# A change to a kernel

A Trainium2 kernel in raw Bass. Each change is traced through the code before it is run; then its result is given, and at the end why.

## The inputs

From the reference program:

~~~python
D_MODEL = 1024
BATCH = 1
SEQ = 512
DEPTH = 1
HEAD_DIM = 64
Q_BLOCK = 128
NSA_Q_HEADS = 8
NSA_KV_GROUPS = 2
NSA_HPG = NSA_Q_HEADS // NSA_KV_GROUPS
CMP_BLOCK = 32
CMP_STRIDE = 16
CMP_HIDDEN = 4 * HEAD_DIM
SLC_BLOCK = 64
N_SELECT = 16
N_LOCAL_FORCED = 2
WIN = 512
DIL_PATTERNS = ((128, 1), (512, 4), (2048, 16))
DIL_HPG = 4
DIL_HEADS = DIL_HPG * len(DIL_PATTERNS)
REL_BUCKETS = 32
REL_MAX_DIST = 2048
N_HEADS_TOTAL = NSA_Q_HEADS + DIL_HEADS
D_FF = 2816
EPS = 1e-6
NEG = -1e30
BIG = 1e30
NSA_Q_W = NSA_Q_HEADS * HEAD_DIM
NSA_KV_W = NSA_KV_GROUPS * HEAD_DIM
DIL_W = DIL_HEADS * HEAD_DIM
PROJ_WIDTHS = (NSA_Q_W, NSA_KV_W, NSA_KV_W, NSA_KV_W, NSA_KV_W, NSA_KV_W, NSA_KV_W,
               3 * NSA_Q_HEADS, DIL_W, DIL_W, DIL_W, D_MODEL, D_MODEL)
PROJ_WIDTH = sum(PROJ_WIDTHS)
BRANCH_A_W = NSA_Q_W
BRANCH_B_W = DIL_HPG * HEAD_DIM
kernel_name = "hybrid_nsa_dilated_macaron_block"
_drawn_inputs = setup_inputs
def setup_inputs(seed: int = 0) -> dict:
    key = jax.random.key(seed)
    ks = jax.random.split(key, 24)
    def w(k, shape, fan_in):
        return jax.random.normal(k, shape, jnp.float32) * fan_in ** -0.5
    def gain(k):
        return 1.0 + 0.05 * jax.random.normal(k, (DEPTH, D_MODEL), jnp.float32)
    L = DEPTH
    return {
        "x": jax.random.normal(ks[0], (BATCH, SEQ, D_MODEL), jnp.float32),
        "ffn1_norm_pre": gain(ks[1]),
        "ffn1_w_gu": w(ks[2], (L, D_MODEL, 2 * D_FF), D_MODEL),
        "ffn1_w_down": w(ks[3], (L, D_FF, D_MODEL), D_FF),
        "ffn1_norm_post": gain(ks[4]),
        "mix_norm_pre": gain(ks[5]),
        "w_in": w(ks[6], (L, D_MODEL, PROJ_WIDTH), D_MODEL),
        "cmp_pos_k": 0.1 * jax.random.normal(ks[7], (L, CMP_BLOCK, HEAD_DIM), jnp.float32),
        "cmp_w1_k": w(ks[8], (L, CMP_BLOCK * HEAD_DIM, CMP_HIDDEN), CMP_BLOCK * HEAD_DIM),
        "cmp_w2_k": w(ks[9], (L, CMP_HIDDEN, HEAD_DIM), CMP_HIDDEN),
        "cmp_pos_v": 0.1 * jax.random.normal(ks[10], (L, CMP_BLOCK, HEAD_DIM), jnp.float32),
        "cmp_w1_v": w(ks[11], (L, CMP_BLOCK * HEAD_DIM, CMP_HIDDEN), CMP_BLOCK * HEAD_DIM),
        "cmp_w2_v": w(ks[12], (L, CMP_HIDDEN, HEAD_DIM), CMP_HIDDEN),
        "w_branch_nsa": w(ks[13], (L, BRANCH_A_W, D_MODEL), BRANCH_A_W),
        "w_branch_dil": w(ks[14], (L, BRANCH_B_W, D_MODEL), BRANCH_B_W),
        "w_out": w(ks[15], (L, D_MODEL, D_MODEL), D_MODEL),
        "mix_norm_post": gain(ks[16]),
        "ffn2_norm_pre": gain(ks[17]),
        "ffn2_w_gu": w(ks[18], (L, D_MODEL, 2 * D_FF), D_MODEL),
        "ffn2_w_down": w(ks[19], (L, D_FF, D_MODEL), D_FF),
        "ffn2_norm_post": gain(ks[20]),
        "rel_bias": 0.1 * jax.random.normal(ks[21], (REL_BUCKETS, N_HEADS_TOTAL), jnp.float32),
    }
def setup_inputs(seed=0):
    import zlib
    import numpy as np
    out = dict(_drawn_inputs(seed))
    spreads = {}
    factors = {'cmp_pos_k': 5.941, 'ffn2_norm_post': 3.745}
    for name, (base, spread) in spreads.items():
        noise = np.random.default_rng([zlib.crc32(name.encode()), seed]).standard_normal(out[name].shape)
        drawn = base * np.exp(spread * noise) if base else spread * noise
        out[name] = __import__('jax').numpy.asarray(drawn.astype(out[name].dtype))
    for name, factor in factors.items():
        out[name] = (out[name] * factor).astype(out[name].dtype)
    return out
~~~

## The kernel

This version passes the check below. Parts that the changes do not touch are left out, as marked.

~~~python
import math
import concourse.bass as bass
import numpy as np
from concourse import mybir
F32 = mybir.dt.float32
F32R = mybir.dt.float32r
ALU = mybir.AluOpType
ACT = mybir.ActivationFunctionType
AX_X = mybir.AxisListType.X
P = 128
S, D, F = 512, 1024, 2816
NT = S // P
KD = D // P
KF = F // P
HD = 64
NSA_H, NSA_G, HPG = 8, 2, 4
DIL_H, SLOTS = 12, 4
CB, CS = 32, 16
NCMP = (S - CB) // CS + 1
CPAD = 32
# ... lines 21 to 33 left out
DIL_KEYS = 2 * P
# ... lines 35 to 51 left out
NPROJ, NV, NCOMP = 10, 4, 4
MIX = PROJ + NPROJ
GATE = MIX + NV + NCOMP
# ... lines 55 to 60 left out
PAIR_PROJ = UP
PAIR_GATE = PAIR_PROJ + NV
# ... lines 63 to 69 left out
def bucket_table():
# ... lines 71 to 76 left out
    d0 = DIL_KEYS - 1 - np.arange(D0_W)
# ... lines 78 to 82 left out
    keep[D2_AT:TAB_W] = d1 % 4 == 0
    keep &= dist >= 0
    out = np.zeros((BUCKETS + 1, TAB_W), np.float32)
    out[bucket(dist), i] = keep
# ... lines 87 to 109 stand in the diff
    DIL, CMP, NSA = units()
    NDU, NNU = len(DIL), len(NSA)
    N0 = NDU + NT
    K = 1024
# ... lines 114 to 116 left out
    def at(name, offset, shape, dt=F32):
        return nc.alloc_sbuf_tensor_at(name, [P] + shape, dt, offset=base + offset)
# ... lines 119 to 124 left out
    R = 96 * K
    Y = R + 88 * K
    SM = Y + 16 * K
# ... lines 128 to 142 left out
    qn = at("qn", R, [4, S])
# ... lines 144 to 149 left out
    bias_cT = at("bias_cT", R + 64 * K, [NSA_G, S])
    o_dil = at("o_dil", R + 68 * K, [3, 4, SLOTS, HD])
    s_sb = at("s_sb", R + 80 * K, [2, S])
    p_sb = at("p_sb", R + 84 * K, [2, S])
    pT_sb = at("pT_sb", R + 88 * K, [2, S])
    y_nsa = at("y_nsa", R + 92 * K, [NT, NSA_H, HD])
    wg_raw = at("wg_raw", R + 68 * K, [KD, 24])
    wg_hi = at("wg_hi", R + 68 * K + 768, [KD, 24], F32R)
    wg_lo = at("wg_lo", R + 69 * K + 512, [KD, 24], F32R)
    w2k = at("w2k", R + 70 * K + 256, [2, 2, HD])
    w2v = at("w2v", R + 71 * K + 256, [2, HD])
    vb_hi = at("vb_hi", R + 72 * K, [16, 64], F32R)
    vb_lo = at("vb_lo", R + 76 * K, [16, 64], F32R)
    blk = at("blk", R + 80 * K, [16, 64])
    kb_hi = at("kb_hi", R + 84 * K, [16, 64], F32R)
# ... lines 165 to 171 stand in the diff
    f_nsa = at("f_nsa", R + 102 * K + 512, [2, 8])
    f_c = at("f_c", R + 102 * K + 640, [NT, 8])
    nm_c = at("nm_c", R + 102 * K + 768, [2, 8])
    den_c = at("den_c", R + 102 * K + 832, [8])
    st_p = at("st_p", R + 103 * K, [4, 4, SLOTS])
# ... lines 177 to 181 left out
    o_tmp = at("o_tmp", R + 32 * K, [2, S])
    sig = at("sig", R + 16 * K, [2 * KD, S])
# ... lines 184 to 197 left out
    rb = at("rb", SM, [S])
    hid_k = at("hid_k", R + 88 * K, [2, 64])
    hid_v = at("hid_v", SM + 2 * K, [2, NSA_G, HPG, CPAD])
    ident = small("ident", [P])
# ... lines 202 to 208 left out
    stat_m = small("stat_m", [16])
    stat_d = small("stat_d", [16])
# ... lines 211 to 216 left out
    kc_pad = small("kc_pad", [2 * NSA_G, CPAD])
    ps = nc.alloc_psum_tensor("ps", [P, 8, S], F32)
# ... lines 219 to 226 left out
    sem = lambda name: nc.alloc_semaphore(name)
# ... lines 228 to 231 left out
    hi_ready, lo_ready, w_used = sem("hi_ready"), sem("lo_ready"), sem("w_used")
# ... lines 233 to 237 left out
    act_read, dve_read = sem("act_read"), sem("dve_read")
# ... lines 239 to 242 left out
    xhi_ready, xlo_ready, gates_scaled, gn_scaled, rstd_s_done = (
        sem("xhi_ready"), sem("xlo_ready"), sem("gates_scaled"), sem("gn_scaled"), sem("rstd_s_done"))
    rstd_s_ready = sem("rstd_s_ready")
    oT_done, out_stored = sem("oT_done"), sem("out_stored")
    biases_loaded, bias_n_loaded, cmp_loaded = sem("biases_loaded"), sem("bias_n_loaded"), sem("cmp_loaded")
    wg_loaded, wg_hi_ready, wg_lo_ready = sem("wg_loaded"), sem("wg_hi_ready"), sem("wg_lo_ready")
    gn_done, gates_ready = sem("gn_done"), sem("gates_ready")
    pairs_loaded, blk_ready, bhi_ready, blo_ready = [sem("pair_k_loaded"), sem("pair_v_loaded")], sem("blk_ready"), sem("bhi_ready"), sem("blo_ready")
    hid_ready, c2_done, kc_ready = sem("hid_ready"), sem("c2_done"), sem("kc_ready")
    hidT_done, hidT_ready, g_row_ready, gT_done = sem("hidT_done"), sem("hidT_ready"), sem("g_row_ready"), sem("gT_done")
    s_done, s_biased, p_ready, pT_done, pT_ready, o_read = (
        sem("s_done"), sem("s_biased"), sem("p_ready"), sem("pT_done"), sem("pT_ready"), sem("o_read"))
    yc_ready = sem("yc_ready")
    stats_stored, stats_loaded, e_in, e_ready, c_ready, c_stored, c_loaded = (
        sem("stats_stored"), sem("stats_loaded"), sem("e_in"), sem("e_ready"), sem("c_ready"), sem("c_stored"), sem("c_loaded"))
    w2_loaded = sem("w2_loaded")
    cT_gains = sem("gains_transposed")
    gains_ready = sem("gains_ready")
    o_nsa_read = sem("o_nsa_read")
    pv_done = sem("pv_done")
    odil_scaled, ydT_done, yd_summed, ydhi_ready, ydlo_ready = (
        sem("odil_scaled"), sem("ydT_done"), sem("yd_summed"), sem("ydhi_ready"), sem("ydlo_ready"))
    y_nsa_ready, ynT_done, ynhi_ready, ynlo_ready = sem("y_nsa_ready"), sem("ynT_done"), sem("ynhi_ready"), sem("ynlo_ready")
# ... lines 266 to 269 left out
    heads2 = lambda ap: ap.rearrange("p (a b) -> p a b", b=HD)
    by_k = lambda ap: ap.rearrange("(k p) c -> p k c", p=P)
    MODES = ((0, 0), (0, 1), (1, 0))
    ring = (ring_hi, ring_lo)
    xn = (xn_hi, xn_lo)
    hT = (hT_hi, hT_lo)
    def stat_dil(row):
        _, j, t, _ = row
        g, slot = j // SLOTS, j % SLOTS
# ... lines 279 to 291 stand in the diff
            to = dst[:, c % 2, :].rearrange("p (k h g d) -> p k h g d", h=2, g=2, d=HD)[:, :, h]
            of = ring_raw[:, c % 2, :].rearrange("p (k g h d) -> p k g h d", h=2, g=2, d=HD)[:, :, :, h]
            out.append((to, of))
        return out
# ... lines 296 to 313 left out
    ALL = DIL + CMP + NSA
    NU = len(ALL)
    block = nc.Block()
    with block:
        @block.sync
        def _(sp):
            for t in range(NT):
                sp.dma_start(x_tok[:, t, :], x[t * P:t * P + P, :]).then_inc(x_loaded[t], 16)
            def load(i, c, first, second):
                if not (isinstance(i, int) and 2 * i + c < 2):
                    sp.wait_ge(lo_ready, 2 * i + (c - 1))
# ... lines 325 to 465 left out
        def _(act):
# ... lines 467 to 563 left out
            for i in range(NPROJ):
# ... lines 565 to 570 left out
                if i in (6, 8):
                    act.wait_ge(blk_ready, 2 if i == 6 else 4)
                    act.activation((kb_hi if i == 6 else vb_hi)[:, :, :], blk[:, :, :], ACT.Copy).then_inc(bhi_ready, 1)
            for i in range(NV):
# ... lines 575 to 582 left out
                e.then_inc(act_read, 1)
                act.wait_ge(w_used, n + 2)
                hi_halves(n + 3)
                if i % 2:
                    act.activation(hid_row[0:64, i // 2, :, :].rearrange("p c j -> p (c j)"), ps[0:64, 4 + i // 2, 0:256],
                                   ACT.Silu).then_inc(hid_ready, 1)
            def exps(u):
                act.wait_ge(s_biased, u + 1)
                if u >= 2:
                    act.wait_ge(pT_done, u - 1)
                if NDU <= u - 2 < N0:
                    act.wait_ge(pT_ready, u - 1)
                if NDU <= u < N0:
                    act.activation(p_sb[:, u % 2, 0:256], s_sb[:, u % 2, 0:256], ACT.Exp, scale=-1.0).then_inc(p_ready, 1)
                    return
                c0 = 0
                for row in ALL[u]:
                    c1 = c0 + P * len(row[3])
                    least, den = stats_of(u)(row)
                    e = act.activation(p_sb[:, u % 2, c0:c1], s_sb[:, u % 2, c0:c1], ACT.Exp, bias=least,
                                       scale=-1.0, accum_out=den)
                    c0 = c1
                e.then_inc(p_ready, 1)
            def take_o(u):
                act.wait_ge(pv_done, u + 1)
# ... lines 608 to 617 stand in the diff
                    take_o(u - 3)
# ... lines 619 to 625 stand in the diff
                both = sig[:, 2 * i:2 * i + 2, :].rearrange("p a b -> p (a b)")
                act.activation(both, both, ACT.Sigmoid).then_inc(act_read, 1)
                hi(0, n + 2)
                if i == 4:
                    for c in range(2):
                        act.wait_ge(yd_summed, 3 * (c + 1))
                        act.activation(yd_hi[:, c, :], yd[:, c, :], ACT.Copy).then_inc(ydhi_ready, 1)
                if i == 6:
                    for c in range(4):
                        act.wait_ge(ynT_done, c + 1)
                        act.activation(yn_hi[:, c, :], ps[:, 4 + c, :], ACT.Copy).then_inc(ynhi_ready, 1)
            hi(0, BDIL + 2)
            for i in range(2):
                for m in range(4 * i, 4 * i + 4):
                    act.wait_ge(merged, m + 1)
                    act.activation(xn_hi[:, m, :], mrg[:, m % 2, 1, :], ACT.Copy).then_inc(mhi_ready, 1)
# ... lines 642 to 652 left out
        def _(dve):
            chained = [0]
            def chain(instruction):
                chained[0] += 1
                instruction.then_inc(dve_chain, 1)
                dve.wait_ge(dve_chain, chained[0])
# ... lines 659 to 768 left out
            def take(dst, n, scale, strided):
                for c in range(2):
                    to, of, by = dst[:, c, :], ps[:, 2 * (n % 2) + c, :], rb[:, :]
                    if strided:
                        to = to.rearrange("p (r l) -> p l r", r=4)
                        of, by = of.rearrange("p (l r) -> p l r", r=4), by.rearrange("p (l r) -> p l r", r=4)
# ... lines 775 to 791 left out
            for i in range(NPROJ):
# ... lines 793 to 804 left out
                if i == 1:
                    dve.wait_ge(wg_hi_ready, 1)
                    dve.tensor_tensor(wg_lo[:, :, :], wg_raw[:, :, :], f32(wg_hi[:, :, :]), ALU.subtract).then_inc(wg_lo_ready, 1)
# ... lines 808 to 813 left out
            for i in range(NV):
# ... lines 815 to 820 left out
                    dve.wait_ge(rstd_s_ready, 1)
                for t in (2, 3):
                    e = dve.tensor_scalar(v_all[:, t, 256 * i:256 * i + 256], ps[:, 2 * ((MIX + i) % 2) + 1, (t - 2) * 256:(t - 1) * 256],
                                          (rstd if i < 2 else rstd_s)[:, t:t + 1], None, ALU.mult)
# ... lines 825 to 847 stand in the diff
                    return bias_d0[:, h, DIL_KEYS - P * len(keys):DIL_KEYS]
                if kind == "d12":
                    return bias_d12[:, h - SLOTS, :]
                return bias_n[:, h, S - P * len(keys):S]
            def add_bias(u):
                dve.wait_ge(s_done, u + 1)
                if u >= 2:
# ... lines 855 to 861 stand in the diff
                                      nm_c[:, t % 2, :].rearrange("p (h g) -> p h g", g=NSA_G).unsqueeze(3)
                                      .broadcast_to([P, HPG, NSA_G, CPAD]), ALU.subtract).then_inc(s_biased, 1)
                    return
                c0 = 0
# ... lines 866 to 872 stand in the diff
            def take_pT(u):
                dve.wait_ge(pT_done, u + 1)
# ... lines 875 to 881 stand in the diff
            def cmp_sums(t):
                u = NDU + t
                dve.wait_ge(p_ready, u + 1)
                chain(dve.tensor_reduce(den_c[:, :], by_head(p_sb[:, u % 2, 0:256]), AX_X, ALU.add))
            def cmp_factors(t):
                chain(dve.reciprocal(den_c[:, :], den_c[:, :]))
                chain(dve.tensor_tensor(f_c[:, t, :], den_c[:, :], gates[:, t, :, 0], ALU.mult))
                if t == 0:
                    chain(dve.tensor_scalar(f_c[:, t, :], f_c[:, t, :], valid[:, :], None, ALU.mult))
            def cmp_out(t):
# ... lines 892 to 919 stand in the diff
                chain(dve.tensor_tensor(w_n[:, :, :], st(0, 0), st(1, 0), ALU.min))
                chain(dve.tensor_tensor(w_n[:, :, :], w_n[:, :, :], st(2, 0), ALU.min))
                for g in range(3):
                    e = dve.tensor_tensor(e_n[:, g, :, :], st(g, 0), w_n[:, :, :], ALU.subtract)
                e.then_inc(e_in, 1)
            def dil_norm():
# ... lines 926 to 928 left out
                for g in (1, 2):
                    chain(dve.tensor_tensor(st(g, 1), e_n[:, g, :, :], st(g, 1), ALU.mult))
                    chain(dve.tensor_tensor(w_n[:, :, :], w_n[:, :, :], st(g, 1), ALU.add))
                chain(dve.reciprocal(w_n[:, :, :], w_n[:, :, :]))
# ... lines 933 to 949 stand in the diff
                if 2 <= u < NU + 2:
                    take_pT(u - 2)
                if NDU <= u - 2 < N0:
                    cmp_factors(u - 2 - NDU)
                i = u - N0
                if i == 6:
# ... lines 956 to 965 stand in the diff
            for i in range(NGATE):
                n = GATE + i
                dve.wait_ge(w_used, n + 1)
                for c in range(2):
                    e = dve.tensor_tensor(sig[:, 2 * i + c, :], ps[:, 2 * (n % 2) + c, :], rb[:, :], ALU.mult)
                e.then_inc(gates_scaled, 1)
                if i not in (3, NGATE - 1):
                    lo(0, GATE + i + 2)
                if i == 3:
                    for c in range(2):
                        for g in range(3):
# ... lines 977 to 980 left out
                            else:
                                dve.wait_ge(yd_summed, 3 * c + g)
                                dst = yd[:, c, :].rearrange("p (l r) -> p r l", r=4)
                                dve.tensor_tensor(dst, src.rearrange("p (r l) -> p r l", r=4), dst,
                                                  ALU.add).then_inc(yd_summed, 1)
# ... lines 986 to 994 left out
            for m in range(KD):
                if m == 4:
                    lo(0, BDIL + 1)
                dve.wait_ge(act_read, PAIR_GATE + 4 + m // 2 + 1)
                dve.wait_ge(*b_event(m))
                dve.tensor_tensor(sig[:, KD + m, :], sig[:, KD + m, :], ps[:, 4 + m % 4, :], ALU.mult).then_inc(b_gated, 1)
            lo(0, BDIL + 2)
            for m in range(KD):
# ... lines 1003 to 1005 left out
                dve.tensor_tensor(mrg[:, m % 2, 0, :], sig[:, m, :], ps[:, m % 4, :], ALU.mult).then_inc(a_gated, 1)
                dve.wait_ge(a_gated, m + 1)
                dve.tensor_tensor(mrg[:, m % 2, 1, :], mrg[:, m % 2, 0, :], sig[:, KD + m, :], ALU.add).then_inc(merged, 1)
# ... lines 1009 to 1024 left out
            for j in range(2 * NT):
                half, t = j // NT, j % NT
                dve.wait_ge(oT_done, j + 1)
                dve.scalar_tensor_tensor(out=o_tok[:, t, half * S:half * S + S], in0=ps[:, j, :], scalar=rstd[:, t:t + 1],
                                         in1=x_fin[half][:, t, :], op0=ALU.mult, op1=ALU.add).then_inc(o_ready, 1)
        @block.tensor
        def _(pe):
            def part(kind, slot, k0, width):
                return ring[kind][:, slot, k0:k0 + width]
            def cols_step(slot, norm=None, between={}):
                for k in range(KD):
                    if k in between:
                        between[k]()
                    if norm is not None:
                        pe.wait_ge(*xlo_event(norm, k))
                    for c in range(2):
                        for i, (a, b) in enumerate(MODES):
                            e = pe.matmul(ps[:, 2 * slot + c, :], part(a, slot, k * 256 + c * P, P), xn[b][:, k, :],
                                          start=(k == 0 and i == 0), stop=(k == KD - 1 and i == 2))
                e.then_inc(w_used, 1)
            def keep_warm(n, bank):
                for _ in range(n):
                    pe.matmul(ps[:, bank, 0:P], ident[:, :], ident[:, :], start=True, stop=True)
            def column_sums(bank, src, first, last):
                for t in range(NT):
# ... lines 1050 to 1059 left out
            def transpose_gains():
                pe.wait_ge(gains_loaded, 112)
                pe.transpose(ps[:, 6, 0:80], gains_row[0:80, :], ident[0:80, 0:80]).then_inc(cT_gains, 1)
# ... lines 1063 to 1075 left out
            def sum_squares(p, bank):
# ... lines 1077 to 1079 left out
                column_sums(bank, square_of(p, KD - 1)[:, :], False, True).then_inc(ss_done, 1)
# ... lines 1081 to 1151 left out
            def proj(i, u):
                pe.wait_ge(lo_ready, 2 * i + (PROJ + u + 1))
                first = isinstance(i, int) and i == 0
                if not first:
                    pe.wait_ge(dve_read, 2 * i + (u - 1))
# ... lines 1157 to 1163 left out
            def compress(i):
                n = MIX + 2 * i + 1
                pe.wait_ge(lo_ready, n + 1)
                kv = i // 2
                if i % 2 == 0:
                    pe.wait_ge(blo_ready, kv + 1)
                blocks = ((kb_hi, kb_lo), (vb_hi, vb_lo))[kv]
                for l in range(8):
                    for q, (a, b) in enumerate(MODES):
                        e = pe.matmul(ps[0:64, 4 + kv, 0:256], blocks[b][:, 8 * (i % 2) + l, :], part(a, n % 2, l * 256, 256),
                                      start=(i % 2 == 0 and l == 0 and q == 0), stop=(i % 2 == 1 and l == 7 and q == 2),
                                      skip_group_check=True)
# ... lines 1176 to 1179 left out
            for i in range(NV):
                n = MIX + 2 * i
                pair = 2 * ((MIX + i) % 2)
                pe.wait_ge(lo_ready, n + 1)
                pe.wait_ge(act_read, PAIR_PROJ + i - 1)
                pe.wait_ge(dve_read, NPROJ + i - 1)
                for t in range(NT):
                    tokens = slice(t * P, t * P + P) if i < 2 else slice(t, S, 4)
                    for k in range(KD):
                        for q, (a, b) in enumerate(MODES):
                            e = pe.matmul(ps[:, pair + t // 2, (t % 2) * 256:(t % 2) * 256 + 256],
                                          xn[b][:, k, tokens], part(a, n % 2, k * 256, 256),
# ... lines 1192 to 1224 stand in the diff
                before, after = widen(row)
                kind, h, t, keys = row
                if kind[0] == "d":
                    rows = slice((h % 2) * HD, (h % 2) * HD + HD)
                    q = qd[rows, h // 2, t * P:t * P + P]
                    k = kd[rows, h // 2, keys[0] * P:(keys[-1] + 1) * P]
                    v = [v_all[:, x, 256 + h * HD:256 + h * HD + HD + after] for x in keys]
                else:
                    g = h // HPG
                    rows = slice(g * HD, g * HD + HD)
                    q = qn[rows, h % HPG, t * P:t * P + P]
                    k = kv4[rows, 2 + (kind == "w"), keys[0] * P:(keys[-1] + 1) * P]
                    c0 = (kind == "w") * P + g * HD
# ... lines 1238 to 1271 stand in the diff
                if NDU <= u < N0:
                    t = u - NDU
                    if t == 1:
                        pe.wait_ge(o_read, NDU)
                    if t >= 2:
                        pe.wait_ge(yc_ready, t - 1)
                    for g in range(NSA_G):
                        e = pe.matmul(ps[:, 7 - t % 2, g * 256:g * 256 + 256], pT_sb[:, u % 2, g * P:g * P + P],
                                      vc_diag[:, g, :], start=True, stop=True)
                    e.then_inc(pv_done, 1)
                    return
                x = 0
# ... lines 1284 to 1333 stand in the diff
                        pe.wait_ge(odil_scaled, 4 * (g + 1))
                    if 3 * c + g >= 4:
                        pe.wait_ge(yd_summed, 3 * c + g - 3)
                    for r in range(4):
# ... lines 1338 to 1344 stand in the diff
                for t in range(NT):
# ... lines 1346 to 1352 stand in the diff
            ydp, ynp = (yd_hi, yd_lo), (yn_hi, yn_lo)
            for m in range(KD):
                if m >= 4:
                    pe.wait_ge(b_gated, m - 3)
# ... lines 1357 to 1361 left out
            pe.wait_ge(act_read, PAIR_FFN2)
            for m in range(KD):
                n = BNSA + m // 4
                if m % 4 == 0:
                    pe.wait_ge(lo_ready, n + 1)
# ... lines 1367 to 1374 left out
            for i in range(4):
                n = OUT + i
                pe.wait_ge(lo_ready, n + 1)
# ... lines 1378 to 1407 left out
def kernel(**inputs):
# ... lines 1409 to 1418 left out
    for name, a in arrays.items():
        args.append(nc.dram_tensor(name, a.shape, mybir.dt.from_np(a.dtype), kind="ExternalInput").ap())
    args.append(nc.dram_tensor("out", (S, D), F32, kind="ExternalOutput").ap())
# ... lines 1422 to 1424 left out
~~~

## The check

Each version is built for the chip and then run in the instruction-level simulator with its race detector on. The run must end, and the outputs must be finite and agree with the reference within bounds. A version can fail by a data race, a semaphore race, a deadlock, NaN or inf, wrong values, a read of memory that it has not written, or a refusal by the build. The simulator fills memory that was never written with NaN and refuses most reads of bytes that still belong to an earlier tile. The race detector takes semaphore waits and drains, with what follows from them, as order. Queue order serves between TensorE's matmuls and transposes, except in the row-tile case below; on another engine it does not order a compute instruction's write after an earlier compute instruction's read, whatever the distance. It also counts as data races, when nothing orders them, two engines on one PSUM bank and 32-partition quadrant, reads included; two matmuls from different row tiles of one tiling mode into one bank and quadrant; and two Pool instructions in which different Q7 cores both read or both write the same 16 partitions, the cores being counted from each operand's start partition. A wait on an engine's compute instruction covers its earlier compute instructions. Most reads of SBUF or PSUM bytes last written under another tensor's name are refused, padding included.

## Change 1, to the kernel above

~~~diff
--- before.py
+++ after.py
@@ -87,23 +87,26 @@
     out[BUCKETS] = ~keep
     return out
 def units():
-    dil, nsa = [], []
+    def of_dil(j):
+        if j < SLOTS:
+            return [[("d0", j, t, [t - 1, t] if t else [0]) for t in (0, 1)],
+                    [("d0", j, t, [t - 1, t]) for t in (2, 3)]]
+        return [[("d12", j, r, [r]) for r in range(4)]]
+    def of_nsa(h):
+        full = lambda b, t: (b, h, t, list(range(t + 1)))
+        return [[full("s", 3)], [full("w", 3)], [full("s", 1), full("w", 1)],
+                [full("s", 0), full("s", 2)], [full("w", 2), full("w", 0)]]
+    two = lambda a, b: [u for ab in zip(a, b) for u in ab]
+    dil = [u for j in range(0, DIL_H, 2) for u in two(of_dil(j), of_dil(j + 1))]
     cmp_ = [[("c", None, t, [0, 1])] for t in range(NT)]
-    for j in range(DIL_H):
-        if j < SLOTS:
-            dil.append([("d0", j, t, [t - 1, t] if t else [0]) for t in (0, 1)])
-            dil.append([("d0", j, t, [t - 1, t]) for t in (2, 3)])
-        else:
-            dil.append([("d12", j, r, [r]) for r in range(4)])
-    for c in range(NSA_H):
-        h = c // 2 + HPG * (c % 2)
-        full = lambda b, t: (b, h, t, list(range(t + 1)))
-        nsa += [[full("s", 1), full("w", 1)], [full("s", 3)], [full("w", 3)],
-                [full("s", 0), full("s", 2)], [full("w", 2), full("w", 0)]]
+    nsa = [u for j in range(HPG) for u in two(of_nsa(j), of_nsa(j + HPG))]
     return dil, cmp_, nsa
 def place(row):
-    kind, _, t, _ = row
-    return (t // 2 * 2 if t % 2 else 4 + t // 2) + (kind == "w") * (1 if t % 2 else 2)
+    kind, h, t, _ = row
+    b, half = int(kind == "w"), h // HPG
+    if t == 3:
+        return 2 * b + half
+    return 4 + 2 * half + b if t == 1 else 4 * b + 2 * half + t // 2
 def layer_kernel(nc, x, g1_pre, w1_gu, w1_down, g1_post, gm_pre, w_in, pos_k, cw1_k, cw2_k,
                  pos_v, cw1_v, cw2_v, w_bn, w_bd, w_out, gm_post, g2_pre, w2_gu, w2_down, g2_post,
                  rel, onehot, out):
@@ -165,7 +168,7 @@
     kb_lo = at("kb_lo", R + 88 * K, [16, 64], F32R)
     pair_k = at("pair_k", R + 92 * K, [NSA_G, S])
     pair_v = at("pair_v", R + 96 * K, [NSA_G, S])
-    hid_row = at("hid_row", R + 80 * K, [2, 2, P])
+    hid_row = at("hid_row", R + 89 * K, [2, 2, P])
     gates_row = at("gates_row", R + 96 * K, [S])
     vc_diag = at("vc_diag", R + 100 * K + 128, [NSA_G, HPG * HD])
     gates = at("gates", R + 102 * K + 128, [NT, NSA_H, 3])
@@ -279,13 +282,11 @@
         if g == 0:
             return st_0[:, t, 0, slot:slot + 1], st_0[:, t, 1, slot:slot + 1]
         return (st_p[:, t, 2 * (g - 1), slot:slot + 1], st_p[:, t, 2 * (g - 1) + 1, slot:slot + 1])
-    def stat_nsa(turn):
-        def of(row):
-            i = 8 * (turn % 2) + place(row)
-            return stat_m[:, i:i + 1], stat_d[:, i:i + 1]
-        return of
+    def stat_nsa(row):
+        i = 8 * (1 - row[2] % 2) + place(row)
+        return stat_m[:, i:i + 1], stat_d[:, i:i + 1]
     def stats_of(u):
-        return stat_dil if u < NDU else stat_nsa((u - N0) // 5)
+        return stat_dil if u < NDU else stat_nsa
     def paired_views(dst, c):
         out = []
         for h in range(2):
@@ -608,10 +609,10 @@
                 _, j, r0, _ = ALL[u][0]
                 rows = len(ALL[u])
                 act.activation(o_dil[:, j // SLOTS, r0:r0 + rows, j % SLOTS, :],
-                               heads2(ps[:, 5 + u % 2, 0:HD * rows]), ACT.Copy).then_inc(o_read, 1)
+                               heads2(ps[:, 6 + u % 2, 0:HD * rows]), ACT.Copy).then_inc(o_read, 1)
             for u in range(NU):
                 exps(u)
-                if u == 5:
+                if u == 1:
                     act.wait_ge(gn_scaled, 1)
                     act.activation(gates_row[0:24, :], gates_row[0:24, :], ACT.Sigmoid).then_inc(g_row_ready, 1)
                 if 3 <= u < NDU + 3:
@@ -619,7 +620,6 @@
                 if u == N0 + 8:
                     act.wait_ge(e_in, 1)
                     act.activation(e_n[:, :, :, :], e_n[:, :, :, :], ACT.Exp, scale=-1.0).then_inc(e_ready, 1)
-            act.wait_ge(y_nsa_ready, 1)
             for i in range(NGATE):
                 n = GATE + i
                 act.wait_ge(gates_scaled, i + 1)
@@ -825,23 +825,6 @@
                 e.then_inc(dve_read, 1)
                 lo_halves(n + 2, 2 * i + 1)
                 lo_halves(n + 3, 2 * i + 2)
-            dve.wait_ge(hidT_done, 1)
-            dve.tensor_copy(hid_k[:, :, :].rearrange("p c n -> p (c n)"), ps[:, 6, 0:P])
-            for g in range(NSA_G):
-                e = dve.tensor_copy(hid_v[:, :, g, :, :],
-                                    ps[:, 6, P:2 * P].rearrange("p (c g n) -> p g c n", g=NSA_G, n=CPAD)[:, g].unsqueeze(2)
-                                    .broadcast_to([P, 2, HPG, CPAD]))
-            e.then_inc(hidT_ready, 1)
-            dve.wait_ge(c2_done, 1)
-            for g in range(NSA_G):
-                rows = slice(g * HD, g * HD + HD)
-                dve.tensor_copy(kc_pad[rows, g, :], ps[rows, 5, g * CPAD:g * CPAD + CPAD])
-            for h in range(HPG):
-                rows = slice(h * CPAD, (h + 1) * CPAD)
-                e = dve.tensor_copy(vc_diag[rows, :, h * HD:h * HD + HD], heads2(ps[rows, 5, P:2 * P]))
-            e.then_inc(kc_ready, 1)
-            dve.wait_ge(gn_done, 1)
-            dve.tensor_tensor(gates_row[0:24, :], ps[0:24, 7, :], rb[0:24, :], ALU.mult).then_inc(gn_scaled, 1)
             def bias_of(row):
                 kind, h, t, keys = row
                 if kind == "d0":
@@ -855,7 +838,7 @@
                     dve.wait_ge(p_ready, u - 1)
                 if NDU <= u < N0:
                     t = u - NDU
-                    sc = ps[:, u % 3, 0:256]
+                    sc = ps[:, u % 4, 0:256]
                     chain(dve.tensor_reduce(nm_c[:, t % 2, :], sc.rearrange("p (h n) -> p h n", n=CPAD), AX_X, ALU.min))
                     dve.tensor_tensor(s_sb[:, u % 2, 0:256].rearrange("p (g h n) -> p h g n", g=NSA_G, n=CPAD),
                                       sc.rearrange("p (h g n) -> p h g n", g=NSA_G, n=CPAD),
@@ -866,7 +849,7 @@
                 for row in ALL[u]:
                     c1 = c0 + P * len(row[3])
                     least, _ = stats_of(u)(row)
-                    e = dve.tensor_tensor_reduce(out=s_sb[:, u % 2, c0:c1], in0=ps[:, u % 3, c0:c1], in1=bias_of(row),
+                    e = dve.tensor_tensor_reduce(out=s_sb[:, u % 2, c0:c1], in0=ps[:, u % 4, c0:c1], in1=bias_of(row),
                                                  scale=1.0, scalar=BIGGEST, op0=ALU.add, op1=ALU.min, accum_out=least)
                     c0 = c1
                 e.then_inc(s_biased, 1)
@@ -875,7 +858,10 @@
                 if u >= 2:
                     dve.wait_ge(pv_done, u - 1)
                 w = P * sum(len(row[3]) for row in ALL[u])
-                dve.tensor_copy(pT_sb[:, u % 2, 0:w], ps[:, 3 + u % 2, 0:w]).then_inc(pT_ready, 1)
+                if u == 4:
+                    dve.tensor_copy(gates[:, :, :, :].rearrange("p t h b -> p (t h b)"),
+                                    ps[:, 4 + u % 2, w:w + NT * 24]).then_inc(gates_ready, 1)
+                dve.tensor_copy(pT_sb[:, u % 2, 0:w], ps[:, 4 + u % 2, 0:w]).then_inc(pT_ready, 1)
             dve.wait_ge(biases_loaded, 48)
             by_head = lambda ap: ap.rearrange("p (h n) -> p h n", n=CPAD)
             spread_head = lambda ap, n: ap.unsqueeze(2).broadcast_to([P, NSA_H, n])
@@ -892,28 +878,36 @@
                 dve.wait_ge(pv_done, NDU + t + 1)
                 dve.tensor_tensor(y_nsa[:, t, :, :], heads2(ps[:, 7 - t % 2, :]), spread_head(f_c[:, t, :], HD),
                                   ALU.mult).then_inc(yc_ready, 1)
-            def take_head(turn):
-                h = turn // 2 + HPG * (turn % 2)
-                o8 = 8 * (turn % 2)
-                u1 = N0 + 5 * (turn + 1)
+            def take_half(pair, half):
+                o8 = 8 * half
+                u1 = N0 + 10 * pair + (10 if half else 6)
                 dve.wait_ge(p_ready, u1)
-                den = stat_d[:, o8:o8 + 8]
-                f = f_nsa[:, turn % 2, :]
-                chain(dve.reciprocal(f, den))
-                odd, even = f[:, 0:4].rearrange("p (t b) -> p t b", b=2), f[:, 4:8].rearrange("p (b t) -> p t b", b=2)
-                dve.tensor_tensor(odd, odd, gates[:, 1:NT:2, h, 1:3], ALU.mult)
-                chain(dve.tensor_tensor(even, even, gates[:, 0:NT:2, h, 1:3], ALU.mult))
+                f = f_nsa[:, half, :]
+                chain(dve.reciprocal(f, stat_d[:, o8:o8 + 8]))
+                if half:
+                    f4 = f.rearrange("p (b h t) -> p b h t", b=2, h=2)
+                    g4 = gates[:, 0:NT:2, pair::HPG, 1:3].rearrange("p t h b -> p b h t")
+                    chain(dve.tensor_tensor(f4, f4, g4, ALU.mult))
+                else:
+                    f3 = f[:, 0:4].rearrange("p (b h) -> p b h", b=2)
+                    dve.tensor_tensor(f3, f3, gates[:, 3, pair::HPG, 1:3].rearrange("p h b -> p b h"), ALU.mult)
+                    f1 = f[:, 4:8].rearrange("p (h b) -> p h b", b=2)
+                    chain(dve.tensor_tensor(f1, f1, gates[:, 1, pair::HPG, 1:3], ALU.mult))
                 dve.wait_ge(pv_done, u1)
-                o = o_tmp[:, turn % 2, :].rearrange("p (b t d) -> p t b d", b=2, d=HD)
-                o_ps = ps[:, 5 + turn % 2, :]
-                spread4 = lambda ap: ap.unsqueeze(3).broadcast_to([P, 2, 2, HD])
-                dve.tensor_tensor(o[:, 1:NT:2], o_ps[:, 0:256].rearrange("p (t b d) -> p t b d", b=2, d=HD), spread4(odd), ALU.mult)
-                dve.tensor_tensor(o[:, 0:NT:2], o_ps[:, 256:512].rearrange("p (b t d) -> p t b d", b=2, d=HD), spread4(even),
-                                  ALU.mult).then_inc(o_nsa_read, 1)
-                dve.wait_ge(o_nsa_read, turn + 1)
+                dve.tensor_tensor(heads2(o_tmp[:, half, :]), heads2(ps[:, 6 + half, :]),
+                                  f.unsqueeze(2).broadcast_to([P, 8, HD]), ALU.mult).then_inc(o_nsa_read, 1)
+                dve.wait_ge(o_nsa_read, 2 * pair + half + 1)
                 for b in range(2):
-                    chain(dve.tensor_tensor(y_nsa[:, :, h, :], y_nsa[:, :, h, :],
-                                            heads2(o_tmp[:, turn % 2, b * 256:b * 256 + 256]), ALU.add))
+                    if half:
+                        y = y_nsa[:, 0:NT:2, pair::HPG, :].rearrange("p t h d -> p h t d")
+                        o = o_tmp[:, half, :].rearrange("p (b h t d) -> p b h t d", b=2, h=2, d=HD)[:, b]
+                        chain(dve.tensor_tensor(y, y, o, ALU.add))
+                    else:
+                        y = y_nsa[:, 3, pair::HPG, :]
+                        dve.tensor_tensor(y, y, heads2(o_tmp[:, half, 128 * b:128 * b + 128]), ALU.add)
+                        y = y_nsa[:, 1, pair::HPG, :]
+                        o = o_tmp[:, half, 256:512].rearrange("p (h b d) -> p b h d", h=2, d=HD)[:, b]
+                        chain(dve.tensor_tensor(y, y, o, ALU.add))
             def dil_weights():
                 dve.wait_ge(stats_loaded, 16)
                 st = lambda g, k: st_0[:, :, k, :] if g == 0 else st_n[:, :, 2 * (g - 1) + k, :]
@@ -933,17 +927,33 @@
                 for g in (1, 2):
                     dve.tensor_tensor(c_n[:, :, g - 1, :], e_n[:, g, :, :], w_n[:, :, :], ALU.mult)
                 dve.tensor_tensor(e_n[:, 0, :, :], e_n[:, 0, :, :], w_n[:, :, :], ALU.mult).then_inc(c_ready, 1)
-            for u in range(NU + 5):
-                if u == 10:
-                    dve.wait_ge(gT_done, 1)
-                    dve.tensor_copy(gates[:, :, :, :].rearrange("p t h b -> p (t h b)"), ps[:, 7, 0:NT * 24]).then_inc(gates_ready, 1)
+            for u in range(4):
+                add_bias(u)
+            dve.wait_ge(hidT_done, 1)
+            dve.tensor_copy(hid_k[:, :, :].rearrange("p c n -> p (c n)"), ps[:, 6, 0:P])
+            for g in range(NSA_G):
+                e = dve.tensor_copy(hid_v[:, :, g, :, :],
+                                    ps[:, 6, P:2 * P].rearrange("p (c g n) -> p g c n", g=NSA_G, n=CPAD)[:, g].unsqueeze(2)
+                                    .broadcast_to([P, 2, HPG, CPAD]))
+            e.then_inc(hidT_ready, 1)
+            dve.wait_ge(c2_done, 1)
+            for g in range(NSA_G):
+                rows = slice(g * HD, g * HD + HD)
+                dve.tensor_copy(kc_pad[rows, g, :], ps[rows, 6, 256 + g * CPAD:256 + g * CPAD + CPAD])
+            for h in range(HPG):
+                rows = slice(h * CPAD, (h + 1) * CPAD)
+                e = dve.tensor_copy(vc_diag[rows, :, h * HD:h * HD + HD], heads2(ps[rows, 6, 3 * P:4 * P]))
+            e.then_inc(kc_ready, 1)
+            dve.wait_ge(gn_done, 1)
+            dve.tensor_tensor(gates_row[0:24, :], ps[0:24, 7, :], rb[0:24, :], ALU.mult).then_inc(gn_scaled, 1)
+            for u in range(2, NU + 5):
                 if u == NDU:
                     dve.wait_ge(gates_ready, 1)
                 if u == N0:
                     dve.wait_ge(bias_n_loaded, 16)
                 if NDU <= u - 4 < N0:
                     cmp_out(u - 4 - NDU)
-                if u < NU:
+                if 4 <= u < NU:
                     add_bias(u)
                 if NDU <= u - 2 < N0:
                     cmp_sums(u - 2 - NDU)
@@ -956,10 +966,12 @@
                     dil_weights()
                 if i == 11:
                     dil_norm()
-                if i >= 9 and (i - 9) % 5 == 0:
-                    if i == 9:
-                        dve.wait_ge(yc_ready, NT)
-                    take_head((i - 9) // 5)
+                if i == 9:
+                    dve.wait_ge(yc_ready, NT)
+                if i >= 9 and (i - 9) % 10 == 0 and (i - 9) // 10 < HPG:
+                    take_half((i - 9) // 10, 0)
+                if i >= 13 and (i - 13) % 10 == 0:
+                    take_half((i - 13) // 10, 1)
             e = dve.memset(w_n[:, :, :], 0.0)
             e.then_inc(y_nsa_ready, 1)
             dve.wait_ge(y_nsa_ready, 1)
@@ -1192,33 +1204,9 @@
                                           start=(k == 0 and q == 0), stop=(k == KD - 1 and q == 2))
                 e.then_inc(w_used, 1)
                 compress(i)
-            pe.wait_ge(wg_lo_ready, 1)
-            wg = (wg_hi, wg_lo)
-            for k in range(KD):
-                if k == 5:
-                    pe.wait_ge(hid_ready, 2)
-                    for kv in range(2):
-                        for c in range(2):
-                            e = pe.transpose(ps[:, 6, (2 * kv + c) * 64:(2 * kv + c) * 64 + 64], hid_row[0:64, kv, c, :],
-                                             ident[0:64, 0:64])
-                    e.then_inc(hidT_done, 1)
-                for q, (a, b) in enumerate(MODES):
-                    e = pe.matmul(ps[0:24, 7, :], wg[a][:, k, :], xn[b][:, k, :],
-                                  start=(k == 0 and q == 0), stop=(k == KD - 1 and q == 2))
-            e.then_inc(gn_done, 1)
-            pe.wait_ge(w2_loaded, 48)
-            pe.wait_ge(hidT_ready, 1)
-            for c in range(2):
-                pe.matmul(ps[:, 5, 0:64], w2k[:, c, :, :].rearrange("p a b -> p (a b)"), hid_k[:, c, :],
-                          start=(c == 0), stop=(c == 1))
-            for g in range(NSA_G):
-                for c in range(2):
-                    e = pe.matmul(ps[:, 5, P + g * HD:P + g * HD + HD],
-                                  hid_v[:, c, g, :, :].rearrange("p a b -> p (a b)"), w2v[:, c, :], start=(c == 0), stop=(c == 1))
-            e.then_inc(c2_done, 1)
             def widen(row):
                 kind, h, t, _ = row
-                if (kind, t) == ("w", 0) or h == DIL_H - 1:
+                if h == DIL_H - 1 or (kind, t) == ("w", 0) or (h >= HPG and (kind, t) == ("w", 1)):
                     return 0, 0
                 return (HD, 0) if (kind, t) == ("w", 2) else (0, HD)
             def operands(row):
@@ -1238,34 +1226,42 @@
                     v = [v_all[:, x, c0 - before:c0 + HD + after] for x in keys]
                 return q, k, v
             def scores(u):
-                if u >= 3:
+                if u >= 4:
                     pe.wait_ge(s_biased, u - 2)
                 if NDU <= u < N0:
-                    t = u - NDU
-                    tokens = slice(t * P, t * P + P)
-                    by_group = ps[:, u % 3, 0:256].rearrange("p (h g n) -> p g h n", g=NSA_G, n=CPAD)
-                    for g in range(NSA_G):
-                        pe.matmul(by_group[:, g], bias_cT[:, g, tokens], ident[:, :], start=(g == 0), stop=False,
-                                  skip_group_check=True)
-                    for h in range(HPG):
-                        e = pe.matmul(ps[:, u % 3, 64 * h:64 * h + P], qn[:, h, tokens],
-                                      kc_pad[:, :, :].rearrange("p g n -> p (g n)"), start=False, stop=True, skip_group_check=True)
-                    e.then_inc(s_done, 1)
+                    for t in (u - NDU, u - NDU + 1):
+                        tokens = slice(t * P, t * P + P)
+                        bank = (NDU + t) % 4
+                        by_group = ps[:, bank, 0:256].rearrange("p (h g n) -> p g h n", g=NSA_G, n=CPAD)
+                        for g in range(NSA_G):
+                            pe.matmul(by_group[:, g], bias_cT[:, g, tokens], ident[:, :], start=(g == 0), stop=False,
+                                      skip_group_check=True)
+                        for h in range(HPG):
+                            e = pe.matmul(ps[:, bank, 64 * h:64 * h + P], qn[:, h, tokens],
+                                          kc_pad[:, :, :].rearrange("p g n -> p (g n)"), start=False, stop=True, skip_group_check=True)
+                        e.then_inc(s_done, 1)
                     return
                 c0 = 0
-                for row in ALL[u]:
-                    q, k, _ = operands(row)
-                    c1 = c0 + P * len(row[3])
-                    e = pe.matmul(ps[:, u % 3, c0:c1], q, k, start=True, stop=True)
+                for i in range(len(ALL[u])):
+                    c1 = c0 + P * len(ALL[u][i][3])
+                    for half in range(2):
+                        q, k, _ = operands(ALL[u + half][i])
+                        e = pe.matmul(ps[:, (u + half) % 4, c0:c1], q, k, start=True, stop=True)
+                        if i == len(ALL[u]) - 1:
+                            e.then_inc(s_done, 1)
                     c0 = c1
-                e.then_inc(s_done, 1)
             def transposes(u):
                 pe.wait_ge(p_ready, u + 1)
                 if u >= 2:
                     pe.wait_ge(pT_ready, u - 1)
                 n = sum(len(row[3]) for row in ALL[u])
                 for x in range(n):
-                    e = pe.transpose(ps[:, 3 + u % 2, x * P:x * P + P], p_sb[:, u % 2, x * P:x * P + P], ident[:, :])
+                    e = pe.transpose(ps[:, 4 + u % 2, x * P:x * P + P], p_sb[:, u % 2, x * P:x * P + P], ident[:, :])
+                if u == 4:
+                    pe.wait_ge(g_row_ready, 1)
+                    for t in range(NT):
+                        e = pe.transpose(ps[:, 4 + u % 2, n * P + t * 24:n * P + t * 24 + 24],
+                                         gates_row[0:24, t * P:t * P + P], ident[0:24, 0:24])
                 e.then_inc(pT_done, 1)
             def values(u):
                 pe.wait_ge(pT_ready, u + 1)
@@ -1284,50 +1280,76 @@
                 for i, row in enumerate(ALL[u]):
                     _, _, v = operands(row)
                     if u < NDU:
-                        bank, o0 = 5 + u % 2, i * HD
+                        bank, o0 = 6 + u % 2, i * HD
                     else:
-                        bank, o0 = 5 + (u - N0) // 5 % 2, place(row) * HD
+                        bank, o0 = 7 - row[2] % 2, place(row) * HD
                     before, after = widen(row)
                     for j, vj in enumerate(v):
                         e = pe.matmul(ps[:, bank, o0 - before:o0 + HD + after], pT_sb[:, u % 2, x * P:x * P + P], vj,
                                       start=(j == 0), stop=(j == len(v) - 1))
                         x += 1
                 e.then_inc(pv_done, 1)
-            pe.wait_ge(dve_read, NPROJ + NV)
-            pe.wait_ge(act_read, PAIR_GATE)
-            for i in range(NU + 3):
-                if i == 8:
-                    pe.wait_ge(g_row_ready, 1)
-                    for t in range(NT):
-                        e = pe.transpose(ps[:, 7, t * 24:t * 24 + 24], gates_row[0:24, t * P:t * P + P], ident[0:24, 0:24])
-                    e.then_inc(gT_done, 1)
-                if i == NDU:
-                    pe.wait_ge(kc_ready, 1)
-                    pe.wait_ge(cmp_loaded, 16 * NSA_H)
-                    pe.wait_ge(gates_ready, 1)
-                if i < NU:
-                    scores(i)
+            def attend(i):
                 if 2 <= i < NU + 2:
                     transposes(i - 2)
                 u = i - 3
                 if u >= 0:
                     if 2 <= u < NDU:
                         pe.wait_ge(o_read, u - 1)
-                    if u == N0 + 5:
+                    if u == N0:
                         pe.wait_ge(yc_ready, NT)
-                    if u >= N0 + 10 and (u - N0) % 5 == 0:
-                        pe.wait_ge(o_nsa_read, (u - N0) // 5 - 1)
+                    if u >= N0 + 10 and (u - N0) % 10 in (0, 6):
+                        pe.wait_ge(o_nsa_read, (u - N0) // 10 * 2 - 1 + (u - N0) % 10 // 6)
                     values(u)
+            def gate_step(i, between={}):
+                pe.wait_ge(lo_ready, GATE + i + 1)
+                if i:
+                    pe.wait_ge(act_read, PAIR_GATE + i - 1)
+                cols_step((GATE + i) % 2, None, between)
+            pe.wait_ge(dve_read, NPROJ + NV)
+            pe.wait_ge(act_read, PAIR_GATE)
+            scores(0)
+            scores(2)
+            pe.wait_ge(wg_lo_ready, 1)
+            wg = (wg_hi, wg_lo)
+            for k in range(KD):
+                if k == 5:
+                    pe.wait_ge(hid_ready, 2)
+                    for kv in range(2):
+                        for c in range(2):
+                            e = pe.transpose(ps[:, 6, (2 * kv + c) * 64:(2 * kv + c) * 64 + 64], hid_row[0:64, kv, c, :],
+                                             ident[0:64, 0:64])
+                    e.then_inc(hidT_done, 1)
+                for q, (a, b) in enumerate(MODES):
+                    e = pe.matmul(ps[0:24, 7, :], wg[a][:, k, :], xn[b][:, k, :],
+                                  start=(k == 0 and q == 0), stop=(k == KD - 1 and q == 2))
+            e.then_inc(gn_done, 1)
+            pe.wait_ge(w2_loaded, 48)
+            pe.wait_ge(hidT_ready, 1)
+            for c in range(2):
+                pe.matmul(ps[:, 6, 256:320], w2k[:, c, :, :].rearrange("p a b -> p (a b)"), hid_k[:, c, :],
+                          start=(c == 0), stop=(c == 1))
+            for g in range(NSA_G):
+                for c in range(2):
+                    e = pe.matmul(ps[:, 6, 3 * P + g * HD:3 * P + g * HD + HD],
+                                  hid_v[:, c, g, :, :].rearrange("p a b -> p (a b)"), w2v[:, c, :], start=(c == 0), stop=(c == 1))
+            e.then_inc(c2_done, 1)
+            for i in range(2, NU):
+                if i == NDU:
+                    pe.wait_ge(kc_ready, 1)
+                    pe.wait_ge(cmp_loaded, 16 * NSA_H)
+                    pe.wait_ge(gates_ready, 1)
+                if i >= 4 and i % 2 == 0:
+                    scores(i)
+                attend(i)
+            pe.wait_ge(s_biased, NU - 2)
+            gate_step(0, {2: lambda: attend(NU), 5: lambda: attend(NU + 1)})
+            attend(NU + 2)
             pe.wait_ge(s_biased, NU)
             pe.wait_ge(pT_ready, NU)
-            def gate_pair(i):
-                for u in range(2):
-                    pe.wait_ge(lo_ready, 2 * i + (GATE + u + 1))
-                    pe.wait_ge(act_read, 2 * i + (PAIR_GATE + u - 1))
-                    cols_step((GATE + u) % 2)
-            with pe.Fori(0, 2) as i:
-                gate_pair(i)
-            pe.wait_ge(o_nsa_read, NSA_H)
+            for i in range(1, 4):
+                gate_step(i)
+            pe.wait_ge(o_nsa_read, 2 * HPG)
             for c in range(2):
                 for g in range(3):
                     if c == 0:
@@ -1338,7 +1360,8 @@
                         e = pe.transpose(ps[:, 4 + (3 * c + g) % 4, r * P:r * P + P],
                                          o_dil[:, g, r, 2 * c:2 * c + 2, :].rearrange("p a b -> p (a b)"), ident[:, :])
                     e.then_inc(ydT_done, 1)
-            gate_pair(2)
+            for i in (4, 5):
+                gate_step(i)
             pe.wait_ge(yd_summed, 6)
             pe.wait_ge(y_nsa_ready, 1)
             for c in range(4):
@@ -1346,7 +1369,8 @@
                     e = pe.transpose(ps[:, 4 + c, t * P:t * P + P],
                                      y_nsa[:, t, 2 * c:2 * c + 2, :].rearrange("p a b -> p (a b)"), ident[:, :])
                 e.then_inc(ynT_done, 1)
-            gate_pair(3)
+            for i in (6, 7):
+                gate_step(i)
             pe.wait_ge(lo_ready, BDIL + 1)
             pe.wait_ge(ydlo_ready, 2)
             pe.wait_ge(ynlo_ready, 4)
~~~

### Trace

1. The hunks, in order.
- `units`, `place`: units are interleaved by head pairs. NDU = 2·4 + 8 = 16, N0 = 20, NSA has 4·10 = 40 units, NU = 60.
- `hid_row`: R+80K to R+89K.
- `stat_nsa`: the index comes from the parity of t.
- `take_o`: bank 5+u%2 becomes 6+u%2. The g_row sigmoid comes after `exps(1)`, and ACT's wait on `y_nsa_ready` goes.
- DVE: the hidT, c2 and gn block moves behind `add_bias(0..3)`; score banks are u%4; `pT_sb` is read from bank 4+u%2; the gates copy joins `take_pT(4)`.
- `take_head` becomes `take_half`, with banks 6 and 7.
- DVE loop starts at 2, with new take points.
- PE: hidden transposes, gn and c2 move after `scores(0)`, `scores(2)`; c2 uses bank 6; `widen` is changed; `scores` issues pairs; transposes use banks 4/5; value outputs use 6/7; gate steps replace the loop; `gT_done` goes.

2. Paired scores: can two row tiles meet in one bank? For even u, `ALL[u][i]` has partitions 0-63 and `ALL[u+1][i]` has 64-127, into banks u%4 and (u+1)%4. These are different banks. Reuse: `scores(4)` overwrites the banks of units 0 and 1, and waits `s_biased, u - 2` = 2. `scores(58)` waits 56, which covers units 54 and 55. CMP: `scores(16)` does t=0,1 in banks 0,1, and `scores(18)` does t=2,3. `s_done` rises once per unit in unit order. Closed.

3. Start-up: is there a cycle? PE issues scores 0-3. DVE `add_bias(2)` and `(3)` wait `p_ready` 1 and 2. ACT's `exps(0)` and `exps(1)` need only `s_biased` 1 and 2. ACT then waits `gn_scaled`, which DVE gives after `hidT_done`, `c2_done` and `gn_done`, all issued by PE before `attend(2)`. No cycle.

4. `hid_row` spans 89-91K, inside `kb_lo` (88-92K) and `pT_sb` (88-92K). ACT writes it for kv=0 after `act.wait_ge(w_used, n + 2)`, behind the second K compress step; the increment is in lines left out. `take_pT(0)` writes `pT_sb` after DVE has passed `hidT_done`, and `hid_k` is finished by `c2_done`. The old place at 80K would have met `s_sb`, now written early. Closed as far as printed.

5. Bank 6 at start-up: hidden transposes fill columns 0-255, which DVE reads before `hidT_ready`. c2 then writes 256-319 and 384-511, and DVE reads `256 + g * CPAD` and `3 * P:4 * P`. These match. `values(0)` writes bank 6 after `pT_ready` 1, which DVE gives after all those reads. gn in bank 7 is covered likewise.

6. Gates: unit 4 is `("d0", 2, ...)` with 1+2 = 3 blocks, so w = 384 and 384+96 = 480 ≤ 512. PE waits `g_row_ready`, and both copies wait `pT_done` 5. `gates_ready` comes before unit 16. Closed.

7. NSA places. Odd t: s3 0/1, w3 2/3, head j has s1 4 and w1 5, head j+4 has 6 and 7. Even t: 4b+2·half+t/2 fills 0-7. Widening: s3 at place 0 spills into 1 before 1 is written, and so on up to place 7, where `(h >= HPG and (kind, t) == ("w", 1))` stops it. For even t, w2 at 5 widens back to 4 before w0 writes 4. The views in `take_half` (b h, then h b; b h t) agree.

8. NSA bank reuse. The six odd units come first, so u1 = N0+10·pair+6, then +10. For pair 1, values at u=30 wait `o_nsa_read` 1 and at u=36 wait 2. The last pair (u=50, 56) waits 5 and 6. For pair 0, `u == N0` waits `yc_ready` 4, and `cmp_out(3)` runs on DVE at trip 23, needing `pv_done` 20 from `attend(22)`. No cycle.

9. DIL bank reuse: `if 2 <= u < NDU: pe.wait_ge(o_read, u - 1)`. At u=2, bank 6, it waits 1, which is `take_o(0)`. At u=15, bank 7, it waits 14, which is `take_o(13)`. Closed inside DIL.

10. The step from DIL to CMP: who frees bank 7 for u=16? CMP values write `ps[:, 7 - t % 2, ...]`, so t=0 writes bank 7. DIL unit 15 now writes bank 6+15%2 = 7, and ACT reads it by `heads2(ps[:, 6 + u % 2, 0:HD * rows])`. Before the change unit 15 stood in bank 6, which t=1 takes, and the wait sits there: `if t == 1: pe.wait_ge(o_read, NDU)`. For t=0 neither that line nor the `u < NDU` wait applies. The last `o_read` wait on PE is for 14, which does not cover `take_o(15)`.

11. Does another chain order it? ACT runs `take_o(15)` at trip 18, after `exps(18)`. PE runs `values(16)` in `attend(19)`, behind `transposes(17)` (`p_ready` 18, that is `exps(17)`; `pT_ready` 16) and behind `pT_ready` 17. DVE gives `pT_ready` 17 in `take_pT(16)`, preceded by waits on `p_ready` 17 and `pT_done` 17. None of these stands behind `take_o(15)`. In the other direction, `exps(18)` itself waits `pT_ready, u - 1` = 17 because `NDU <= u - 2`. ACT therefore still has an exponential to run when `values(16)` may start, so the write of bank 7 has no order with the ACT read, and will probably come before it.

12. Size of the conflict: unit 15 (a d12 head) has four rows, so ACT reads columns 0-255 of bank 7 on all partitions. `values(16)` with g=0 writes columns 0-255, the same bytes, and g=1 the same bank. The Trainium skill's PSUM page says the hardware does not arbitrate two engines on one bank and quadrant; it raises an error and the data is wrong. t=1 in bank 6 waits for `o_read` 16, which is late but safe for unit 14.

13. Tail: `gate_step(0)` follows `s_biased` 58, which frees banks 0,1. Whether GATE is even rests on a left-out constant. Transposes and values there use banks 4-7. The ACT wait that was dropped is covered, since `gates_scaled` follows `y_nsa_ready` on DVE. Nothing certain here.

14. Weighing: scores, start-up, gates and NSA halves close. The bank shift from 5/6 to 6/7 left the CMP t=0 write without a wait for the read of unit 15. That is unordered on every schedule: a write after read on the same PSUM bytes between TensorE and ScalarE. Wrong values could follow, but the race detector should report the pair first. The forecast is a data race on bank 7 at unit 16.

Verdict before the run: it fails with a data race (chance of passing: 4 in 100).

### Result

The version failed with a data race.

~~~text
PsumBankConflict: PSUM bank conflict (core 0): Activation READ(ps) and the earlier PE WRITE(ps) both use PSUM bank 7, partitions 0-31, and nothing orders them: the earlier instruction is PE instruction #2888 and engine Activation is only synchronized with PE instructions through #2884.
Prior Instruction I-4411 :  PE Matmult out=[dt.float32@ps_set+3840:[[4096, 128], [1, 256]]] in=[dt.float32@vc_diag_98_set+256:[[512, 128], [1, 256]], dt.float32@pT_sb_82_set+128:[[1024, 128], [1, 128]]] start_tensor_calc=True stop_tensor_calc=True tile_size=(128, 128) tile_position=(0, 0)  update:S[pv_done]++1
Current Instruction I-993 : ACT Activation wait:S[pv_done]>=16 out=[dt.float32@o_dil_79_set+2240:[[3072, 128], [256, 4], [1, 64]]] in=[dt.float32@ps_set+3584:[[4096, 128], [1, 256]], 0, 1, 0] func=ActivationFunctionType.Copy  update:S[o_read]++1
~~~

## Trying a fix

Steps 10 to 12 found this fault. The ACT read at `ps_set+3584`, waiting `pv_done>=16`, is `take_o(15)` on bank 7; PE #2888 at `ps_set+3840` is the g=1 matmul of `values(16)`. The repair here puts `o_read` 16 before t=0; that wait still covers t=1.

~~~diff
--- before.py
+++ after.py
@@ -1268,5 +1268,5 @@
                 if NDU <= u < N0:
                     t = u - NDU
-                    if t == 1:
+                    if t == 0:
                         pe.wait_ge(o_read, NDU)
                     if t >= 2:
~~~

With `o_read` 16 awaited at t=0, both CMP banks are free of DIL reads. The new risk is a cycle: `take_o(15)` stands behind `exps(18)`, which needs `s_biased` 19, `pT_done` 17 and `pT_ready` 17. PE has issued `scores(18)`, `transposes(16)` and `values(15)` by `attend(18)`, so none of these needs `values(16)`. The NSA halves and the tail have not yet been reached by a run, and a second fault there is the main doubt. Chance of passing: 84 in 100.

The patched version failed with a data race.

~~~text
PsumBankConflict: PSUM bank conflict (core 0): PE WRITE(ps) and the earlier DVE READ(ps) both use PSUM bank 3, partitions 0-31, and nothing orders them: the earlier instruction is DVE instruction #612 and engine PE is only synchronized with DVE instructions through #609. Two engines may not access one 2048-byte PSUM bank within the same 32-partition quadrant at the same time, reads included and whether or not their bytes overlap (here partitions 0-127 on DVE and 0-127 on PE): the bank is one single-ported RAM per partition and the hardware does not arbitrate. On trn2 the NEFF runs to completion and NRT reports TRAINIUM_NC_ERROR_TYPE_PSUM_COLLISION (NRT_EXEC_COMPLETED_WITH_ERR, code 1004), a colliding read can return corrupted data and a colliding Activation or DVE write is mostly dropped; measured for every pairing of a PE write, an Activation read or write and a DVE read or write in one block, clean across quadrants and across banks. Order the two with a semaphore wait, or put them on different banks. (neuron-cc's scheduler fences such pairs, in a pass concourse does not run; Tile s
~~~

### A second try, on top of the first

The first fault is gone: the ACT and PE pair on bank 7 no longer shows, and one that it hid does. The message is cut before it names the pair: PE writes bank 3, DVE #612 reads it, and PE is synchronized through #609. The likely pair is `add_bias(59)`, bank 59%4 = 3, and `gate_step(0)`. Change 1's `pe.wait_ge(s_biased, NU - 2)` frees only banks 0 and 1, which suits an even GATE; with an odd one, likely behind left-out lines, the step writes 2 and 3. `pT_ready` 57 follows `add_bias(58)` on DVE, so bank 2 is already ordered and bank 3 fails alone. All printed score-bank reuses have their waits. A repair that holds whatever GATE's parity is to await `s_biased` NU before `gate_step(0)`.

~~~diff
--- before.py
+++ after.py
@@ -1343,5 +1343,5 @@
                     scores(i)
                 attend(i)
-            pe.wait_ge(s_biased, NU - 2)
+            pe.wait_ge(s_biased, NU)
             gate_step(0, {2: lambda: attend(NU), 5: lambda: attend(NU + 1)})
             attend(NU + 2)
~~~

`s_biased` 60 comes after the last score read, so `gate_step(0)` may take either bank pair. No cycle arises: `add_bias(59)` needs `s_done` 60, given by `scores(58)`, and `p_ready` 58, whose exponential needs nothing beyond `attend(59)`. Both attends stay inside the gate step. The later identical wait becomes harmless. The doubt is that the cut message leaves the pair inferred, and the later gate steps may hide another fault. Chance of passing: 85 in 100.

The patched version passed the check.

The pass confirms that both waits together satisfy the check; the patched version was not run on a chip. They cure both faults and keep the change, except that the second starts `gate_step(0)` only after `add_bias(59)`, giving up that overlap, and leaves the later `s_biased` NU wait redundant. That GATE is odd was inferred over left-out lines; no run printed it, but the wait before `gate_step(0)` is all that differs between the second failing run and the passing one. No further place to mend shows.

## Why change 1 failed

The rule comes from the check and the Trainium skill's PSUM page: two engines on one bank and quadrant need an order. Before the change, unit 15 sat in bank 5+15%2 = 6, which t=1 took behind `o_read` 16. For the score banks, no gate step came before `pe.wait_ge(s_biased, NU)`, so GATE's parity did not matter.

On a chip (not run) nothing arbitrates: an overlap raises an error and corrupts the read, and an early g=0 write replaces unit 15's output.

The trace in hindsight. The forecast was right about the first fault. Steps 10 and 11 decided it and hold: `o_read` waits end at 14 before t=0, and no other chain helps. Step 12 held g=0 and g=1 both in conflict; the message names g=1. Step 4 rested partly on a left-out increment. Step 13 asked the right question and left it open: it noted that the wait for 58 frees banks 0 and 1 and that GATE's parity stood on a left-out constant. The second run bears out an odd GATE, since with an even one the first gate step would not touch bank 3 and the next comes after `s_biased` NU. The weighing in step 14 did not carry that doubt along. The patched version waits for all 60 units, which holds for either parity.

To carry over. When a change shifts the PSUM banks of one phase or starts the next phase earlier, recompute which banks its last units leave, parity of any offset included, and check that the next phase's first write to each bank is ordered after that bank's last read, by a wait of its own or by one that follows from another.
